# A change to a kernel

A Trainium2 kernel in Tile. Each change is traced through the code before it is run; then its result is given, and at the end why.

## The inputs

From the reference program:

~~~python
D_MODEL = 1024
BATCH = 1
SEQ = 512
DEPTH = 1
POOL_WINDOWS = (2, 4, 8, 16)
POOL_GROUPS = len(POOL_WINDOWS)
POOL_WIDTH = D_MODEL // 2
POOL_GW = POOL_WIDTH // POOL_GROUPS
N_HEADS = 16
HEAD_DIM = 64
N_KV_GROUPS = 2
HPG = N_HEADS // N_KV_GROUPS
NSA_WIDTH = N_HEADS * HEAD_DIM
KV_WIDTH = N_KV_GROUPS * HEAD_DIM
CMP_LEN = 32
CMP_STRIDE = 16
CMP_HIDDEN = 256
SEL_BLOCK = 64
N_SEL = 16
WINDOW = 512
Q_BLOCK = 64
SEL_BONUS = 1e4
NEG_INF = -1e30
ROPE_THETA = 10000.0
D_FF = 4 * D_MODEL
RMS_EPS = 1e-6
IN_SIZES = (POOL_WIDTH, NSA_WIDTH, KV_WIDTH, KV_WIDTH, KV_WIDTH, KV_WIDTH, KV_WIDTH, KV_WIDTH, 3 * N_HEADS, 2 * D_MODEL)
N_IN = sum(IN_SIZES)
IN_SPLITS = tuple(int(v) for v in np.cumsum(IN_SIZES)[:-1])
kernel_name = 'hybrid_pool_nsa_gated_trunk'
_drawn_inputs = setup_inputs
def setup_inputs(seed: int = 0) -> dict:
    key = jax.random.key(seed)
    ks = jax.random.split(key, 20)
    f32 = jnp.float32
    def nrm(k, shape, fan_in):
        return jax.random.normal(k, shape, f32) * (fan_in ** -0.5)
    return {
        'x': jax.random.normal(ks[0], (BATCH, SEQ, D_MODEL), f32),
        'norm_mix': 1.0 + 0.05 * jax.random.normal(ks[1], (DEPTH, D_MODEL), f32),
        'w_in': nrm(ks[2], (DEPTH, D_MODEL, N_IN), D_MODEL),
        'w_pool': nrm(ks[3], (DEPTH, POOL_GROUPS, POOL_GW, POOL_GW), POOL_GW),
        'pool_scale': 1.0 + 0.1 * jax.random.normal(ks[4], (DEPTH, POOL_WIDTH), f32),
        'pe_k': 0.1 * jax.random.normal(ks[5], (DEPTH, CMP_LEN, HEAD_DIM), f32),
        'pe_v': 0.1 * jax.random.normal(ks[6], (DEPTH, CMP_LEN, HEAD_DIM), f32),
        'w_ck1': nrm(ks[7], (DEPTH, CMP_LEN * HEAD_DIM, CMP_HIDDEN), CMP_LEN * HEAD_DIM),
        'w_ck2': nrm(ks[8], (DEPTH, CMP_HIDDEN, HEAD_DIM), CMP_HIDDEN),
        'w_cv1': nrm(ks[9], (DEPTH, CMP_LEN * HEAD_DIM, CMP_HIDDEN), CMP_LEN * HEAD_DIM),
        'w_cv2': nrm(ks[10], (DEPTH, CMP_HIDDEN, HEAD_DIM), CMP_HIDDEN),
        'w_proj_pool': nrm(ks[11], (DEPTH, POOL_WIDTH, D_MODEL), POOL_WIDTH),
        'w_proj_nsa': nrm(ks[12], (DEPTH, NSA_WIDTH, D_MODEL), NSA_WIDTH),
        'w_out': nrm(ks[13], (DEPTH, D_MODEL, D_MODEL), D_MODEL),
        'norm_mlp': 1.0 + 0.05 * jax.random.normal(ks[14], (DEPTH, D_MODEL), f32),
        'w_ff1': nrm(ks[15], (DEPTH, D_MODEL, D_FF), D_MODEL),
        'w_ff2': nrm(ks[16], (DEPTH, D_FF, D_MODEL), D_FF),
        'norm_final': 1.0 + 0.05 * jax.random.normal(ks[17], (D_MODEL,), f32),
    }
def setup_inputs(seed=0):
    import zlib
    import numpy as np
    out = dict(_drawn_inputs(seed))
    spreads = {}
    factors = {'pe_k': 8.0, 'pe_v': 3.605}
    for name, (base, spread) in spreads.items():
        noise = np.random.default_rng([zlib.crc32(name.encode()), seed]).standard_normal(out[name].shape)
        drawn = base * np.exp(spread * noise) if base else spread * noise
        out[name] = __import__('jax').numpy.asarray(drawn.astype(out[name].dtype))
    for name, factor in factors.items():
        out[name] = (out[name] * factor).astype(out[name].dtype)
    return out
~~~

## The kernel

This version passes the check below. Parts that the changes do not touch are left out, as marked.

~~~python
from collections import deque
from contextlib import ExitStack
import numpy as np
import concourse.bacc as bacc
import concourse.bass as bass
import concourse.tile as tile
from concourse import mybir
from concourse._compat import with_exitstack
from concourse.bass_utils import run_bass_kernel_spmd
from concourse.masks import make_identity
F32 = mybir.dt.float32
FR = mybir.dt.float32r
AF = mybir.ActivationFunctionType
ALU = mybir.AluOpType
AX = mybir.AxisListType
D = 1024
S = 512
DFF = 4096
NH = 16
NPAIR = NH // 2
DH = 64
NT = S // 128
S_BANKS, T_BANKS, F_BANKS = 3, 2, 2
LAG, PLAG = 4, 2
P_BUFS, PT_BUFS = 5, 3
CMP_AT = 3
BIG = 1e30
EPS = 1e-6
C_COS, C_SIN, C_MASK, C_COSC, C_SINC, C_RC, C_VAL, C_CM = 0, 512, 1024, 1536, 1568, 1600, 1616, 1620
N_CST = 1620 + 128
# ... lines 31 to 35 left out
    def tables(pos):
        ang = (inv[p % (DH // 2)][:, None] * pos.astype(np.float32)[None, :]).astype(np.float32)
        return np.cos(ang).astype(np.float32), (np.sin(ang).astype(np.float32) * sign)
# ... lines 39 to 51 left out
def trunk(ctx: ExitStack, tc: tile.TileContext, A, out):
    nc = tc.nc
    PE, ACT, DVE, POOL = nc.tensor, nc.scalar, nc.vector, nc.gpsimd
    PSUM = bass.MemoryType.PSUM
    def pool(name, **kw):
        return tc.tile_pool(name=name, bufs=1, reuse_waits="tile", **kw)
# ... lines 58 to 61 left out
    w_pp, w_pn, w_o = A["w_proj_pool"][0], A["w_proj_nsa"][0], A["w_out"][0]
    w_f1, w_f2 = A["w_ff1"][0], A["w_ff2"][0]
    cp = ctx.enter_context(pool("const"))
    wp = ctx.enter_context(pool("weights"))
    ident = cp.tile([128, 128], F32, name="ident")
    eps_t = cp.tile([128, 1], F32, name="eps_t")
    R1 = cp.tile([128, 8, S], FR, name="R1")
    R2 = cp.tile([128, 8, S], FR, name="R2")
    MA = cp.tile([128, 8, S], F32, name="MA")
    GB = cp.tile([128, 8, S], F32, name="GB")
    GBf = GB.rearrange("p j t -> p (j t)")
    WL, LD = [], []
    RAW = 4
    def add_w(key, ap):
        WL.append((key, len(LD)))
        LD.append((ap, None))
    def cols(w, c0, n=128):
        return w[:, c0:c0 + n].rearrange("(k p) c -> p k c", p=128)
    def add_cols(key, w, c0):
        add_w(key, [(cols(w, c0), 0)])
    def add_rows(key, w, r0, c0):
        add_w(key, [(w[r0:r0 + 256, c0:c0 + 512].rearrange("(k p) c -> p k c", p=128), 0)])
    def add_key(k):
        i = int(k[-1]) if k[-1].isdigit() else None
        if k in IN_COLS:
            add_cols(k, w_in, IN_COLS[k])
        elif k[:2] in ("wk", "wv"):
            w = A["w_c" + k[1] + "1"][0]
            add_w(k, [(w[512 * i:512 * i + 512, :].rearrange("(k p) c -> p k c", p=128), 0)])
        elif k[0] == "V":
            k0, k1 = ((0, 3), (3, 6), (6, 8))[i]
            wv = w_in[k0 * 128:k1 * 128, :].rearrange("(k p) c -> p k c", p=128)
            add_w(k, [(wv[:, :, 1920:2048], 0), (wv[:, :, 2176:2352], 128)])
        elif k == "wpool":
            add_w(k, [(w_pool.rearrange("g c d -> c g d"), 0)])
        elif k[:2] == "pp":
            add_w(k, [(w_pp[:, 256 * i:256 * i + 256].rearrange("(k p) c -> p k c", p=128), 0)])
        else:
            c0 = {"u": 0, "q": 512, "ga": 2352, "gb": 3376}[k[:-1]]
            add_cols(k, w_in, c0 + 128 * i)
    IN_COLS = {"ck": 1536, "cv": 1664, "ks": 1792, "kw": 2048}
    P1 = ("ck ks u0 wk0 wk1 u1 wk2 u2 kw wk3 cv V0 V1 V2 wv0 u3 wv1 q0 wv2 wpool ga0 ga1 wv3 ga2 q1 "
          "ga3 ga4 ga5 q2 ga6 ga7 pp0 pp1 pp2 pp3").split()
    FILL2 = "gb0 q3 q4 q5 gb1 gb2 q6 gb3 q7 gb4 gb5 gb6 gb7".split()
    for k in P1 + FILL2:
        add_key(k)
    for j in range(8):
        add_cols(f"pn{j}", w_pn, 128 * j)
    for h in range(2):
        for i in range(4):
            add_rows(f"wo{h}{i}", w_o, 256 * i, 512 * h)
    GROUPS = {}
    FIRST = ("A11", "A12"), ("S1", "S3", "S2"), ("A22", "S4")
    IN_TURN = ("A11", "S2", "S3", "S1", "A12", "A22", "S4")
    def add_group(c, g):
        c0 = 1024 * c + 512 * g
        GROUPS[c, g] = {"raw": {}, "at": {}}
        for q in ("11", "21", "22", "12"):
            r0, o = 512 * (int(q[1]) - 1), c0 + 256 * (int(q[0]) - 1)
            GROUPS[c, g]["at"][q] = len(LD)
            LD.append(([(w_f1[r0:r0 + 512, o:o + 256].rearrange("(k p) c -> p k c", p=128), 0)], (c, g, q)))
    for c in range(4):
        for g in range(2):
            add_group(c, g)
        if c == 0:
            order = [(g, o) for os in FIRST[:1] for o in os for g in range(2)]
            order += [(g, o) for os in FIRST[1:] for g in range(2) for o in os]
        else:
            order = [(g, o) for g in range(2) for o in IN_TURN]
        for g, o in order:
            WL.append((f"{o}{c}{g}", (c, g, o)))
        for h in range(2):
            for i in range(4):
                add_rows(f"f2{c}{h}{i}", w_f2, 1024 * c + 256 * i, 512 * h)
    dest = {}
    raws, hls = {}, {}
    st = {"load": 0, "prep": 0, "use": 0, "kept": 0}
    spare, slots_hl = [], []
    def emit_load():
        i = st["load"]
        if i >= len(LD):
            return False
        segs, quarter = LD[i]
        a = segs[0][0].shape[1]
        b = sum(s.shape[2] for s, _ in segs)
        assert a * b <= 1024
        if quarter is None and not strassen_on() or st["kept"] < RAW:
            st["kept"] += strassen_on()
            t = wp.tile([128, 1024], F32, tag="raw", bufs=RAW, name=f"raw{i}")
        elif spare:
            t = spare.pop(0)
        else:
            return False
        st["load"] += 1
        v = t[:, :a * b].rearrange("p (a b) -> p a b", a=a)
        for s, o in segs:
            nc.sync.dma_start(v[:, :, o:o + s.shape[2]], s)
        if quarter is None:
            raws[i] = (t, a, b)
        else:
            GROUPS[quarter[:2]]["raw"][quarter[2]] = t
        return True
    def strassen_on():
        return st["load"] >= GROUPS[0, 0]["at"]["11"]
    def give_back(*tiles):
        spare.extend(tiles)
        while spare and strassen_on() and emit_load():
            pass
    part = {}
    mode = {"pool": False, "first": True}
    def slot_of(i):
        if not isinstance(WL[i][1], int) or st["kept"]:
            n = len(slots_hl)
            if n < 2:
                slots_hl.append([wp.tile([128, 1024], FR, tag=f"w{e}", bufs=2, name=f"w{e}{i}") for e in "hl"])
            else:
                slots_hl.append(slots_hl.pop(0))
            return slots_hl[-1]
        return [wp.tile([128, 1024], FR, tag=f"w{e}", bufs=2, name=f"w{e}{i}") for e in "hl"]
    def group_steps(i):
        c, g, o = WL[i][1]
        G = GROUPS[c, g]
        while len(G["raw"]) < 4:
            assert emit_load()
        r = G["raw"]
        sm = GBf[:, 1024 + 1024 * g:2048 + 1024 * g]
        src = {"A11": r["11"], "A12": r["12"], "A22": r["22"], "S1": sm, "S2": r["11"], "S3": r["21"], "S4": r["12"]}[o]
        h, l = slot_of(i)
        ACT.activation(h, src, AF.Copy)
        yield
        DVE.tensor_tensor(l, src, h.bitcast(F32), op=ALU.subtract)
        if o == "A11":
            yield
            DVE.tensor_tensor(sm, r["21"], r["22"], op=ALU.add)
            yield
            DVE.tensor_tensor(r["21"], r["11"], r["21"], op=ALU.subtract)
            yield
            DVE.tensor_tensor(r["11"], sm, r["11"], op=ALU.subtract)
        elif o == "A12":
            yield
            DVE.tensor_tensor(r["12"], r["12"], r["11"], op=ALU.subtract)
        G["done"] = G.get("done", "") + o
        dead = {"S3": "21", "A22": "22", "S4": "12"}.get(o)
        if o in ("A12", "S2") and "A12" in G["done"] and "S2" in G["done"]:
            dead = "11"
        hls[i] = tuple(x.rearrange("p (a b) -> p a b", a=4) for x in (h, l))
        if dead:
            give_back(r[dead])
    def emit_prep_half():
        i = st["prep"]
        if i >= len(WL):
            return
        if not isinstance(WL[i][1], int):
            if "gen" not in part:
                part["gen"] = group_steps(i)
            if next(part["gen"], True):
                part.clear()
                st["prep"] += 1
            return
        at = WL[i][1]
        if "h" not in part:
            while st["load"] <= at:
                assert emit_load()
            if WL[i][0] in dest:
                h, l = dest[WL[i][0]][:2]
            else:
                h, l = slot_of(i)
            part.update(h=h, l=l, half=0)
        h, l = part["h"], part["l"]
        t, a, b = raws[at]
        n = a * b
        cut = (a // 2) * b
        sl = slice(0, cut) if part["half"] == 0 else slice(cut, n)
        if sl.stop > sl.start:
            if mode["first"]:
                POOL.tensor_scalar(h[:, sl], t[:, sl], 1.0, 1.0, op0=ALU.mult, op1=ALU.mult)
            else:
                ACT.activation(h[:, sl], t[:, sl], AF.Copy)
            eng = POOL if mode["first"] or part["half"] and mode["pool"] else DVE
            eng.tensor_tensor(l[:, sl], t[:, sl], h[:, sl].bitcast(F32), op=ALU.subtract)
        if part["half"] == 0:
            part["half"] = 1
            return
        part.clear()
        st["prep"] += 1
        raws.pop(at)
        if st["load"] > RAW + GROUPS[0, 0]["at"]["11"]:
            give_back(t)
        else:
            emit_load()
            if st["kept"] == RAW:
                give_back()
        hls[i] = (h[:, :n].rearrange("p (a b) -> p a b", a=a), l[:, :n].rearrange("p (a b) -> p a b", a=a))
    def ahead():
        i = st["prep"]
        if i >= len(WL) or i > st["use"] + 3:
            return
        if st["kept"] and WL[i][0] not in dest:
            if sum(WL[j][0] not in dest for j in range(st["use"] - 1, i)) < max(2, len(slots_hl)):
                emit_prep_half()
            return
        place = dest.get(WL[i][0], (None, None, "ring"))[2]
        if any(dest.get(WL[j][0], (None, None, "ring"))[2] == place for j in range(st["use"], i)):
            return
        emit_prep_half()
    def use(key):
        i = st["use"]
        st["use"] += 1
        assert WL[i][0] == key, (WL[i][0], key)
        while st["prep"] <= i:
            emit_prep_half()
        return hls.pop(i)
    def mms(ps, prods, first=True, last=True):
        n = len(prods)
        for j, (a, b) in enumerate(prods):
            PE.matmul(ps, a, b, start=first and j == 0, stop=last and j == n - 1, skip_group_check=True)
    def split_products(aH, aL, bH, bL):
        return [(aH, bH), (aH, bL), (aL, bH)]
    def pieces(ps, prods, k=4):
        n = len(prods)
        step = (n + k - 1) // k
        for s in range(0, n, step):
            e = min(n, s + step)
            mms(ps, prods[s:e], first=s == 0, last=e == n)
            ahead()
            yield
    side = deque()
    def step_side():
        for _ in range(len(side)):
            g = side.popleft()
            try:
                next(g)
                side.append(g)
            except StopIteration:
                pass
    def drain_side():
        while side:
            step_side()
    def run(gen):
        for _ in gen:
            step_side()
    hT = (R1, R2)
    f_banks = [2]
    def fm_products(wH, wL, xT, sub=0, nk=8, tok=slice(0, S)):
        prods = []
        for k in range(nk):
            prods += split_products(wH[:, k, 128 * sub:128 * sub + 128], wL[:, k, 128 * sub:128 * sub + 128],
                                    xT[0][:, k, tok], xT[1][:, k, tok])
        return prods
    def fm_halves(keys, psp, posts, tag, xT):
        ws, ps = [], []
        for h in range(2):
            tok = slice(256 * h, 256 * h + 256)
            for i, k in enumerate(keys):
                if h == 0:
                    ws.append(use(k))
                    ps.append(psp.tile([128, S], F32, tag=tag[0], bufs=tag[1], name="psF"))
                prods = fm_products(ws[i][0], ws[i][1], xT, tok=tok)
                for j, (a, b) in enumerate(prods):
                    PE.matmul(ps[i][:, tok], a, b, start=h == 0 and j == 0, stop=h == 1 and j == len(prods) - 1,
                              skip_group_check=True)
                    if j % 12 == 11:
                        ahead()
                        step_side()
                if h == 1:
                    r = posts[i](ps[i])
                    if r is not None:
                        side.append(r)
                yield
    def fm(key, psp, post, xT=hT, sub=0, nk=8):
        wH, wL = use(key) if isinstance(key, str) else key
        ps = psp.tile([128, S], F32, tag="F", bufs=f_banks[0], name="psF")
        yield from pieces(ps, fm_products(wH, wL, xT, sub, nk))
        r = post(ps)
        if r is not None:
            next(r)
            side.append(r)
    def bcast(v, n):
        return bass.AP(tensor=v.tensor, offset=v.offset, ap=[[0, 128], [1, n]])
    POOL.memset(eps_t, EPS)
    tick = cp.tile([128, 1], F32, name="tick")
    ACT.activation(tick, eps_t, AF.Sqrt)
    op = ctx.enter_context(pool("op"))
    oT = op.tile([128, 8, S], F32, name="oT")
    oTf = oT.rearrange("p j t -> p (j t)")
    at = ExitStack()
    ap = at.enter_context(pool("att"))
    cst = ap.tile([128, N_CST], F32, name="cst")
    KH = [ap.tile([128, 4, 2, 128], FR, name=f"KH{g}") for g in range(2)]
    KL = [ap.tile([128, 4, 2, 128], FR, name=f"KL{g}") for g in range(2)]
    VV = ap.tile([128, 4, 2, 2, 128], FR, name="VV")
    GT = ap.tile([128, NT, 48], F32, name="GT")
    KC = [ap.tile([128, 64], FR, name=f"KC{g}") for g in range(2)]
    VC = [[ap.tile([128, 128], FR, name=f"VC{g}{o}") for o in range(2)] for g in range(2)]
    PC = ap.tile([128, NT, 2, 64], FR, name="PC")
# ... lines 357 to 362 left out
    grow = p0.tile([1, D], F32, name="grow")
    ones = p0.tile([1, 128], F32, name="ones")
    gB = p0.tile([128, D], F32, name="gB0")
    xt = [p0.tile([128, D], F32, name=f"x{i}") for i in range(NT)]
# ... lines 367 to 382 left out
    identR = cp.tile([128, 128], FR, name="identR")
    DVE.tensor_copy(identR, ident)
    POOL.memset(ones, 1.0)
    psg = [ps1.tile([128, 512], F32, tag="M", bufs=2, name="psM") for _ in range(2)]
    for h in range(2):
        PE.matmul(psg[h], ones, grow[:, 512 * h:512 * h + 512], start=True, stop=True)
        DVE.tensor_copy(gB[:, 512 * h:512 * h + 512], psg[h])
    rr = [p0.tile([128, 3], F32, name=f"r{i}") for i in range(NT)]
    trs = {}
    def sums0(i):
        junk = p0.tile([128, D], F32, tag="junk", bufs=1, name="junk")
        ACT.activation(junk, xt[i], AF.Square, accum_out=rr[i][:, 0:1])
        ACT.activation(rr[i][:, 1:2], rr[i][:, 0:1], AF.Sqrt, bias=eps_t, scale=1.0 / D)
        DVE.reciprocal(rr[i][:, 2:3], rr[i][:, 1:2])
        for h in range(2):
            c = slice(512 * h, 512 * h + 512)
            DVE.scalar_tensor_tensor(xt[i][:, c], xt[i][:, c], rr[i][:, 2:3], gB[:, c], op0=ALU.mult, op1=ALU.mult)
    def turn0(i):
        trs[i] = []
        for a in range(2):
            pt = ps1.tile([128, 4, 128], F32, tag="V", bufs=4, name="psTr")
            for k in range(4):
                PE.transpose(pt[:, k, :], xt[i][:, 512 * a + 128 * k:512 * a + 128 * k + 128], ident)
            trs[i].append(pt)
    def evac0(i):
        sl = slice(128 * i, 128 * i + 128)
        for a in range(2):
            ks = slice(4 * a, 4 * a + 4)
            ACT.activation(hT[0][:, ks, sl], trs[i][a], AF.Copy)
            DVE.tensor_tensor(hT[1][:, ks, sl], trs[i][a], hT[0][:, ks, sl].bitcast(F32), op=ALU.subtract)
    sums0(0)
    sums0(1)
# ... lines 415 to 436 left out
    for r in VC:
        for v in r:
            POOL.memset(v.bitcast(F32), 0.0)
    scored = {"pairs": 0, "rope": 0}
    last_exp = []
    def rope(ps, scale, done, after=0):
        assert not scored["rope"]
        scored["rope"] = 1
        xr = ap.tile([128, S], F32, tag="rx", bufs=1, name="rx")
        sw = ap.tile([128, S], F32, tag="rs", bufs=1, name="rs")
        ACT.activation(xr, ps, AF.Copy, scale=scale)
        for b in range(4):
            a = b ^ 1
            nc.sync.dma_start(sw[32 * b:32 * b + 32, :], xr[32 * a:32 * a + 32, :])
        yield
        eng = POOL if mode["pool"] else DVE
        hs = [slice(0, S // 2), slice(S // 2, S)]
        for c in hs:
# ... lines 455 to 460 left out
        for c in hs:
            yield
            DVE.tensor_tensor(xr[:, c], xr[:, c], sw[:, c], op=ALU.add)
        while scored["pairs"] < after:
            yield
        for _ in done(xr):
            yield
        scored["rope"] = 0
    def k_done(br):
        def done(k):
            for g in range(2):
                r = [slice(64 * h, 64 * h + 64) for h in range(2)]
                src = k[r[g], :].rearrange("p (a b) -> p a b", a=4)
                for h in range(2):
                    ACT.activation(KH[g][r[h], :, br, :], src, AF.Copy)
                yield
                DVE.tensor_tensor(KL[g][r[g], :, br, :], src, KH[g][r[g], :, br, :].bitcast(F32), op=ALU.subtract)
                yield
                ACT.activation(KL[g][r[1 - g], :, br, :], KL[g][r[g], :, br, :].bitcast(F32), AF.Copy)
        return done
    Q = {}
    def q_done(p):
        def done(q):
            t = ap.tile([128, 2, S], FR, tag="Q", bufs=3, name="Q")
            ACT.activation(t[0:64, 0, :], q[0:64, :], AF.Copy)
            ACT.activation(t[64:128, 1, :], q[64:128, :], AF.Copy)
            yield
            DVE.tensor_tensor(t[64:128, 0, :], q[0:64, :], t[0:64, 0, :].bitcast(F32), op=ALU.subtract)
            yield
            DVE.tensor_tensor(t[0:64, 1, :], q[64:128, :], t[64:128, 1, :].bitcast(F32), op=ALU.subtract)
            Q[p] = t
        return done
    with ExitStack() as c1:
        p1 = c1.enter_context(pool("p1"))
        w2d = p1.tile([128, 2, 2, 128], F32, name="w2d")
# ... lines 496 to 500 left out
        pec = p1.tile([128, 36], F32, name="pec")
        wkt = [p1.tile([128, 1024], FR, name=f"wkt{e}") for e in range(2)]
# ... lines 503 to 505 left out
        def cmp_first(kv):
            def post(ps):
# ... lines 508 to 519 left out
                t = p1.tile([128, 16, 128], FR, tag="cA", bufs=1, name="cA")
# ... lines 521 to 526 left out
        def cmp_mlp1(kv, i):
            if i == 0:
                cps[kv] = ps1.tile([128, 256], F32, tag="V", bufs=4, name="psC1")
# ... lines 530 to 540 left out
        def cmp_rest(kv, ps):
# ... lines 542 to 562 left out
            pt = ps1.tile([128, 2, 64], F32, tag="M", bufs=2, name="psM")
            for i in range(2):
                PE.transpose(pt[:, i, :], b[:, 128 * i:128 * i + 128], ident[0:64, 0:64])
            gt = p1.tile([128, 2, 64], F32, tag="cg", bufs=2, name="cg")
# ... lines 567 to 569 left out
            pm = ps1.tile([128, 2, 64], F32, tag="M", bufs=2, name="psM")
            if kv == "k":
# ... lines 572 to 576 left out
                kk = p1.tile([128, 2, 64], F32, name="kk")
# ... lines 578 to 599 left out
        wpl = [p1.tile([128, 4, 128], FR, name=f"wpl{e}") for e in range(2)]
# ... lines 601 to 603 left out
        yd = [p1.tile([128, 4, S], FR, name=f"yd{e}") for e in range(2)]
# ... lines 605 to 631 left out
        def project_v():
            psv = [ps1.tile([128, 304], F32, tag="V", bufs=4, name=f"psV{i}") for i in range(NT)]
# ... lines 634 to 652 left out
        def pool_out(g):
            ps = ps1.tile([128, S], F32, tag="F", bufs=2, name="psF")
            mms(ps, split_products(wpl[0][:, g, :], wpl[1][:, g, :], yd[0][:, g, :], yd[1][:, g, :]))
            sc = pec[:, 32 + g:33 + g]
            ACT.activation(yd[0][:, g, :], ps, AF.Copy, scale=sc)
            DVE.scalar_tensor_tensor(yd[1][:, g, :], ps, sc, yd[0][:, g, :].bitcast(F32), op0=ALU.mult,
                                     op1=ALU.subtract)
        first_posts += [cmp_first("k"), lambda ps: rope(ps, -0.125, k_done(0))]
        next(first)
        pr = ps1.tile([128, 36], F32, tag="F", bufs=2, name="psF")
# ... lines 663 to 683 left out
                def post(ps, j=i):
                    ACT.activation(MA[:, j, :], ps, AF.Sigmoid)
# ... lines 686 to 691 left out
                    def post(ps, jj=2 * i + e):
                        DVE.tensor_tensor(MA[:, jj, :], ps, MA[:, jj, :], op=ALU.mult)
# ... lines 694 to 696 left out
    OT = hT
    def merge(j, ps):
        DVE.tensor_tensor(GB[:, j, :], ps, GB[:, j, :], op=ALU.mult)
        DVE.tensor_tensor(GB[:, j, :], GB[:, j, :], MA[:, j, :], op=ALU.add)
    with ExitStack() as c2:
        p2 = c2.enter_context(pool("p2"))
        ps2 = c2.enter_context(pool("ps2", space=PSUM))
        def fill2():
# ... lines 705 to 711 left out
                    def post(ps, i=i):
                        ACT.activation(GB[:, i, :], ps, AF.Copy)
# ... lines 714 to 716 left out
            early[0] = use("pn0") + (ps2.tile([128, S], F32, tag="F", bufs=F_BANKS, name="psF"),)
# ... lines 718 to 726 left out
        def split_ready():
            while free and ready:
                p, half = ready.pop(0)
                c = slice(256 * half, 256 * half + 256)
                ACT.activation(OT[0][:, p, c], oT[:, p, c], AF.Copy)
                DVE.tensor_tensor(OT[1][:, p, c], oT[:, p, c], OT[0][:, p, c].bitcast(F32), op=ALU.subtract)
                split.add((p, half))
        def proj_k(w, k):
            mms(w[2], split_products(w[0][:, k, :], w[1][:, k, :], OT[0][:, k, :], OT[1][:, k, :]),
                first=k == 0, last=k == 7)
# ... lines 737 to 740 left out
        def fill(n=1):
            for _ in range(n):
                if next(filler, True):
                    return False
                fdone[0] += 1
            return True
        PTc = {}
        def cmp_scores(p):
            g = p // 4
            ps = ps2.tile([128, NT, 2, 64], F32, tag="S", bufs=S_BANKS, name="psC")
# ... lines 751 to 754 left out
            w = p2.tile([128, NT, 2, 64], F32, tag="cw", bufs=1, name="cw")
            s8 = p2.tile([128, 3, 8], F32, tag="c8", bufs=1, name="c8")
# ... lines 757 to 782 left out
            pt = ps2.tile([128, S], F32, tag="T", bufs=T_BANKS, name="psT")
# ... lines 784 to 786 left out
            t = p2.tile([128, S], FR, tag="pc", bufs=1, name="pc")
            ACT.activation(t, pt, AF.Copy)
            PTc[p] = t
        slots = []
# ... lines 791 to 798 left out
        live = {}
        PT = {}
        O = {}
        def score_pe(i):
# ... lines 803 to 805 left out
            ps = ps2.tile([128, S], F32, tag="S", bufs=S_BANKS, name="psS")
# ... lines 807 to 814 left out
        def blocks(i):
            p, half, br, qb, h = slots[i]
            nb = qb + 1
            if half == 0:
                return [(b, 128 * nb * b, nb) for b in range(2)]
            return [(br, 0, nb)]
        def smax(i):
            p, half, br, qb, h = slots[i]
            ps = live[i]
            sm = p2.tile([128, 3, 2], F32, tag="sm", bufs=6, name="sm")
            P = p2.tile([128, S], F32, tag="P", bufs=P_BUFS, name="P")
            for e, (b, o, nb) in enumerate(blocks(i)):
# ... lines 827 to 832 left out
                DVE.tensor_tensor_reduce(out=P[:, o:o + n].rearrange("p (a c) -> p a c", c=128), in0=s, in1=m,
                                         scale=1.0, scalar=3e38, op0=ALU.add, op1=ALU.min,
                                         accum_out=sm[:, 0, e:e + 1])
            live[i] = (ps, sm, P)
        def expo(i):
            p, half, br, qb, h = slots[i]
            ps, sm, P = live[i]
            for e, (b, o, nb) in enumerate(blocks(i)):
                c = P[:, o:o + 128 * nb]
                last_exp[:] = [ACT.activation(c, c, AF.Exp, bias=sm[:, 0, e:e + 1], scale=-1.0,
                                              accum_out=sm[:, 1, e:e + 1])]
        def weight(i):
            p, half, br, qb, h = slots[i]
            ps, sm, P = live[i]
            head = 2 * p + h
            bl = blocks(i)
            nb_ = len(bl)
            c = 3 * head + 1 + bl[0][0]
            DVE.reciprocal(sm[:, 2, 0:nb_], sm[:, 1, 0:nb_])
            for e, (b, o, nb) in enumerate(bl):
                n = 128 * nb
                POOL.tensor_scalar(P[:, o:o + n], P[:, o:o + n], sm[:, 2, e:e + 1], GT[:, qb, c + e:c + e + 1],
                                   op0=ALU.mult, op1=ALU.mult)
        def pt_tile(i):
            p, half, br, qb, h = slots[i]
            key = (p, br, qb)
            if key not in PT:
                PT[key] = [p2.tile([128, 4, 2, 128], FR, tag=f"PT{e}", bufs=PT_BUFS, name="PT") for e in range(2)]
            return PT[key]
        def turn_pe(i):
            p, half, br, qb, h = slots[i]
            ps, sm, P = live[i]
            n = sum(b[2] for b in blocks(i))
            pt = ps2.tile([128, S], F32, tag="T", bufs=T_BANKS, name="psT")
            for j in range(n):
                PE.transpose(pt[:, 128 * j:128 * j + 128], P[:, 128 * j:128 * j + 128], ident)
            live[i] = (pt, n)
        def turn_views(i):
            h = slots[i][4]
            pt, n = live[i]
            tH, tL = pt_tile(i)
            return pt[:, 0:128 * n].rearrange("p (a c) -> p a c", c=128), tH[:, 0:n, h, :], tL[:, 0:n, h, :]
        def turn_hi(i):
            src, dH, dL = turn_views(i)
            ACT.activation(dH, src, AF.Copy)
        def turn_lo(i):
            src, dH, dL = turn_views(i)
            DVE.tensor_tensor(dL, src, dH.bitcast(F32), op=ALU.subtract)
            live.pop(i)
        def pv(i):
            p, half, br, qb, h = slots[i]
            g = p // 4
            if (p, half) not in O:
                O[p, half] = [ps2.tile([128, 2, 2, 128], F32, tag="O", bufs=1, name="psO"), 2 if half == 0 else 4]
# ... lines 887 to 893 left out
            tH, tL = PT.pop((p, br, qb))
            kbs = [(b, k) for b in ((0, 1) if br is None else (br,)) for k in range(qb + 1)]
            for j, (b, k) in enumerate(kbs):
                for t in (tH, tL):
                    PE.matmul(ps[:, qb % 2, :, :], VV[:, k, b, g, :], t[:, j, :, :], start=False,
                              stop=last and j == len(kbs) - 1 and t is tL, skip_group_check=True)
            return last
        def o_evac(p, half):
            ps = O.pop((p, half))[0]
            t = p2.tile([64, 2, 2, 128], F32, tag="ot", bufs=1, name="ot")
            ACT.activation(t, ps[64:128], AF.Copy)
            for h in range(2):
                DVE.tensor_tensor(oT[64 * h:64 * h + 64, p, 256 * half:256 * half + 256].rearrange(
                    "p (q c) -> p q c", q=2), ps[0:64, :, h, :], t[:, :, h, :], op=ALU.add)
            ready.append((p, half))
            split_ready()
        side.append(cmp_scores(0))
        while 0 not in PTc:
            fill()
            step_side()
# ... lines 914 to 916 left out
        after = deque()
        score_pe(0)
        for i in range(n + LAG + PLAG):
            if i < n:
                p = slots[i][0]
                if i % 12 == 3 and p + 1 < NPAIR:
                    while p + 1 not in Q:
                        fill()
                        step_side()
                if i % 12 == CMP_AT and p + 1 < NPAIR:
                    side.append(cmp_scores(p + 1))
            if i + 1 < n:
                score_pe(i + 1)
# ... lines 930 to 942 left out
            want = done0 + (total - done0) * (i + 1) // (n + LAG + PLAG)
            while fdone[0] < want and fill():
                pass
            if i < 5:
                fill()
            j = t - PLAG
            if 0 <= j < n and j % 2 == 1 and pv(j):
                o_evac(*slots[j][0:2])
        for _ in filler:
            pass
        drain_side()
        early[1] = use("pn1") + (ps2.tile([128, S], F32, tag="F", bufs=F_BANKS, name="psF"),)
# ... lines 955 to 964 left out
        merge(1, early[1][2])
    at.close()
    give_back(*(oTf[:, 1024 * i:1024 * i + 1024] for i in range(4)))
    p3 = ctx.enter_context(pool("p3"))
    ps3 = ctx.enter_context(pool("ps3", space=PSUM))
    X1 = [p3.tile([128, D], F32, name=f"x1_{t}") for t in range(NT)]
    gB = p3.tile([128, D], F32, name="gB1")
    sq = p3.tile([128, NT, 8], F32, name="sq")
# ... lines 973 to 975 left out
    def bank():
        return ps3.tile([128, S], F32, tag="B", bufs=8, name="psB")
    def fm3(key, post, xT):
        wH, wL = use(key)
        ps = bank()
        for _ in pieces(ps, fm_products(wH, wL, xT)):
            step_side()
        post(ps)
    def tm3(key, half, aT, post):
        ps = [bank() for _ in range(NT)]
        for i in range(4):
            wH, wL = use(f"{key}{half}{i}")
            for t in range(NT):
                sl = slice(128 * t, 128 * t + 128)
                prods = []
                for k in range(2):
                    prods += split_products(aT[0][:, 2 * i + k, sl], aT[1][:, 2 * i + k, sl], wH[:, k, :], wL[:, k, :])
                mms(ps[t], prods, first=i == 0, last=i == 3)
                ahead()
# ... lines 995 to 997 left out
    def tm3_resident(key, half, aT, post, parts=None):
        ws = [use(f"{key}{half}{i}") for i in range(4)]
        for t in range(NT):
            sl = slice(128 * t, 128 * t + 128)
            n = 256 if parts and t == NT - 1 else 512
            for c in range(0, 512, n):
                ps = bank()[:, 0:n]
                prods = []
                for k in range(8):
                    wH, wL = ws[k // 2]
                    prods += split_products(aT[0][:, k, sl], aT[1][:, k, sl], wH[:, k % 2, c:c + n],
                                            wL[:, k % 2, c:c + n])
                for _ in pieces(ps, prods):
                    step_side()
                if n == 512:
                    post(t, ps)
                else:
                    parts(c, ps)
    def keep(keys, tiles):
        for i, k in enumerate(keys):
            dest[k] = [t.rearrange("p k c -> p (k c)")[:, 1024 * i:1024 * i + 1024] for t in tiles] + [k]
    p4 = ctx.enter_context(pool("p4"))
    MAf = MA.rearrange("p j t -> p (j t)")
    def quarter(f, i):
        return f[:, 1024 * i:1024 * i + 1024].rearrange("p (k t) -> p k t", k=4)
    XQ = {b: quarter(MAf, i) for i, b in enumerate(("11", "12", "21", "22"))}
    XT = quarter(GBf, 0)
    turned = [0]
    Rf = [R.rearrange("p j t -> p (j t)") for R in (R1, R2)]
    XB = {b: [quarter(f, i) for f in Rf] for i, b in enumerate(("11", "21", "22", "T1"))}
    def add_x(t, h, ps):
        DVE.tensor_tensor(X1[t][:, 512 * h:512 * h + 512], ps, X1[t][:, 512 * h:512 * h + 512], op=ALU.add)
    def square_sum(t, h):
        junk = p4.tile([128, 512], F32, tag="junk", bufs=1, name="junk")
        ACT.activation(junk, X1[t][:, 512 * h:512 * h + 512], AF.Square, accum_out=sq[:, t, h:h + 1])
        if h == 0:
            DVE.tensor_scalar(sq[:, t, 2:3], sq[:, t, 0:1], 1.0 / D, EPS, op0=ALU.mult, op1=ALU.add)
    def normed(t, out_t):
        ACT.activation(sq[:, t, 3:4], sq[:, t, 1:2], AF.Sqrt, bias=sq[:, t, 2:3], scale=1.0 / D)
        DVE.reciprocal(sq[:, t, 4:5], sq[:, t, 3:4])
        for h in range(2):
            c = slice(512 * h, 512 * h + 512)
            DVE.scalar_tensor_tensor(out_t[:, c], X1[t][:, c], sq[:, t, 4:5], gB[:, c], op0=ALU.mult, op1=ALU.mult)
    with ExitStack() as c3:
        q3 = c3.enter_context(pool("q3"))
        mT = (q3.tile([128, 8, S], FR, name="mH"), q3.tile([128, 8, S], FR, name="mL"))
        W1 = (q3.tile([128, 8, S], FR, name="W1H"), q3.tile([128, 8, S], FR, name="W1L"))
        keep([f"wo1{i}" for i in range(4)], W1)
        ACT.activation(tick, GB[:, 7, 0:1], AF.Sqrt)
        def split_m(j):
            ACT.activation(mT[0][:, j, :], GB[:, j, :], AF.Copy)
            DVE.tensor_tensor(mT[1][:, j, :], GB[:, j, :], mT[0][:, j, :].bitcast(F32), op=ALU.subtract)
        split_m(0)
        split_m(1)
        for j in range(2, 8):
            def post(ps, j=j):
                merge(j, ps)
                split_m(j)
            fm3(f"pn{j}", post, OT)
        def post0(t, ps):
            add_x(t, 0, ps)
            square_sum(t, 0)
        tm3("wo", 0, mT, post0)
        def to_fm(t):
            xs = q3.tile([128, D], F32, tag="xs", bufs=1, name="xs")
# ... lines 1063 to 1065 left out
            for _ in range(5):
                yield
            th, sl = t // 2, slice(128 * (t % 2), 128 * (t % 2) + 128)
            for a in range(2):
                pt = bank()
                for k in range(4):
                    PE.transpose(pt[:, 128 * k:128 * k + 128], xs[:, 512 * a + 128 * k:512 * a + 128 * k + 128], ident)
                src = pt[:, :].rearrange("p (k c) -> p k c", k=4)
                b = f"{a + 1}{th + 1}"
                if b != "12":
                    ACT.activation(XB[b][0][:, :, sl], src, AF.Copy)
                ACT.activation(XQ[b][:, :, sl], src, AF.Copy)
                if b != "12":
                    DVE.tensor_tensor(XB[b][1][:, :, sl], src, XB[b][0][:, :, sl].bitcast(F32), op=ALU.subtract)
                yield
            if th == 0:
                return
            for o, d, x, y in (("T1", XT, XQ["12"], XQ["11"]), ("T3", XQ["12"], XQ["22"], XQ["12"]),
                               ("T2", XQ["11"], XQ["22"], XT), ("T4", XQ["21"], XQ["21"], XQ["11"])):
                DVE.tensor_tensor(d[:, :, sl], x[:, :, sl], y[:, :, sl], op=ALU.subtract)
                ACT.activation(XB[o][0][:, :, sl], d[:, :, sl], AF.Copy)
                yield
                DVE.tensor_tensor(XB[o][1][:, :, sl], d[:, :, sl], XB[o][0][:, :, sl].bitcast(F32), op=ALU.subtract)
            turned[0] += t == 3
        PS1 = {}
        def post1(t, ps):
            PS1[t] = ps
            g = to_fm(t)
            next(g)
            side.append(g)
        tm3_resident("wo", 1, mT, post1)
    a4 = ctx.enter_context(pool("a4"))
    for b in ("T2", "T3", "T4"):
        XB[b] = [a4.tile([128, 4, 256], FR, name=f"x{b}{e}") for e in "HL"]
    slots_hl.insert(0, [a4.tile([128, 1024], FR, name=f"w3{e}") for e in "hl"])
    def pair(f, i):
        return f[:, 512 * i:512 * i + 512]
    def product(ps, key, x, first):
        w, n = use(key), 0
        for f in range(2):
            for k in range(4):
                for u, v in ((0, 0), (0, 1), (1, 0)):
                    PE.matmul(ps[:, 256 * f:256 * f + 256], w[u][:, k, 128 * f:128 * f + 128], XB[x][v][:, k, :],
                              start=first and n == 0, stop=n == 23, skip_group_check=True)
                    n += 1
                    if n % 6 == 0:
                        ahead()
                        step_side()
    class Group:
        def __init__(self, c, g, aT):
            self.c, self.g, self.aT = c, g, aT
            self.s = pair(GBf, 6 + g)
            self.u2, self.u3, self.c21 = pair(MAf, 6 + g), pair(MAf, g), pair(MAf, 2 + g)
            self.ps, self.done = {}, set()
        def pe(self, o):
            key = f"{o}{self.c}{self.g}"
            while o in self.NEEDS and self.NEEDS[o] not in self.done:
                step_side()
            if not self.done:
                side.append(self.main())
            if o in self.X:
                name, x = self.X[o]
                self.ps[name] = bank()
                product(self.ps[name], key, x, True)
            else:
                name, x, f, th = self.Y[o]
                product(self.ps[name], key, x, False)
                side.append(self.last(name, f, th))
            self.done.add(o)
        NEEDS = {"A12": "s", "A22": "u3", "S4": "u2"}
        X = {"A11": ("a", "11"), "S2": ("b", "T2"), "S3": ("c", "T3"), "S1": ("d", "T1")}
        Y = {"A12": ("a", "21", 0, 0), "A22": ("c", "T4", 1, 0), "S4": ("d", "22", 0, 1)}
        def main(self):
            while "A11" not in self.done:
                yield
            ACT.activation(self.s, self.ps["a"], AF.Copy)
            self.done.add("s")
            while "S2" not in self.done:
                yield
            yield
            DVE.tensor_tensor(self.u2, self.ps["b"], self.s, op=ALU.add)
            while "S3" not in self.done:
                yield
            yield
            DVE.tensor_tensor(self.u3, self.ps["c"], self.u2, op=ALU.add)
            self.done.add("u3")
            while "S1" not in self.done:
                yield
            yield
            DVE.tensor_tensor(self.u3, self.ps["d"], self.u3, op=ALU.add)
            self.done.add("u2")
            yield from self.act(self.u3, 1, 1)
        def last(self, name, f, th):
            yield
            if name == "a":
                yield from self.act(self.ps["a"], f, th)
                return
            to = {"c": self.c21, "d": self.u2}[name]
            DVE.tensor_tensor(to, self.ps[name], self.u2, op=ALU.add)
            yield from self.act(to, f, th)
        def act(self, src, f, th):
            yield
            r = p4.tile([128, 512], F32, tag="r", bufs=2, name="r")
            ACT.activation(r, src, AF.Relu)
            ACT.activation(r, r, AF.Square)
            hi, lo = (x[:, 4 * self.g + 2 * f:4 * self.g + 2 * f + 2, 256 * th:256 * th + 256] for x in self.aT)
            r = r.rearrange("p (f t) -> p f t", f=2)
            ACT.activation(hi, r, AF.Copy)
            yield
            yield
            DVE.tensor_tensor(lo, r, hi.bitcast(F32), op=ALU.subtract)
    mode["pool"] = False
    for c in range(4):
        aT = [a4.tile([128, 8, S], FR, tag=f"a{e}", bufs=1, name="aT") for e in range(2)]
        gs = [Group(c, g, aT) for g in range(2)]
        if c == 0:
            for o in FIRST[0]:
                for g in gs:
                    g.pe(o)
            while not turned[0]:
                step_side()
            nc.sync.dma_start(gB, bcast(A["norm_final"], D))
            for os in FIRST[1:]:
                for g in gs:
                    for o in os:
                        g.pe(o)
        else:
            for g in gs:
                for o in IN_TURN:
                    g.pe(o)
        drain_side()
        if c < 3:
            for h in range(2):
                tm3(f"f2{c}", h, aT, lambda t, ps, h=h: add_x(t, h, ps))
        else:
            def post0(t, ps):
                add_x(t, 0, ps)
                square_sum(t, 0)
            def post1(t, ps):
                add_x(t, 1, ps)
                square_sum(t, 1)
                o = MA[:, 2 * t:2 * t + 2, :].rearrange("p j c -> p (j c)")
                normed(t, o)
                nc.sync.dma_start(out_d[128 * t:128 * t + 128, :], o)
            last = NT - 1
            o = MA[:, 2 * last:2 * last + 2, :].rearrange("p j c -> p (j c)")
            def parts(c, ps):
                x = X1[last][:, 512 + c:768 + c]
                DVE.tensor_tensor(x, ps, x, op=ALU.add)
                junk = p4.tile([128, 512], F32, tag="junk", bufs=1, name="junk")
                ACT.activation(junk[:, 0:256], x, AF.Square, accum_out=sq[:, last, 1:2])
                if c == 0:
                    POOL.tensor_tensor(o[:, 0:512], X1[last][:, 0:512], gB[:, 0:512], op=ALU.mult)
                    DVE.tensor_scalar(sq[:, last, 2:3], sq[:, last, 1:2], 1.0 / D, sq[:, last, 2:3], op0=ALU.mult,
                                      op1=ALU.add)
                    return
                ACT.activation(sq[:, last, 3:4], sq[:, last, 1:2], AF.Sqrt, bias=sq[:, last, 2:3], scale=1.0 / D)
                DVE.reciprocal(sq[:, last, 4:5], sq[:, last, 3:4])
                ACT.activation(o[:, 0:512], o[:, 0:512], AF.Copy, scale=sq[:, last, 4:5])
                DVE.scalar_tensor_tensor(o[:, 512:], X1[last][:, 512:], sq[:, last, 4:5], gB[:, 512:], op0=ALU.mult,
                                         op1=ALU.mult)
# ... lines 1227 to 1231 left out
NAMES = ["x", "norm_mix", "w_in", "w_pool", "pool_scale", "pe_k", "pe_v", "w_ck1", "w_ck2", "w_cv1", "w_cv2",
         "w_proj_pool", "w_proj_nsa", "w_out", "norm_mlp", "w_ff1", "w_ff2", "norm_final"]
def kernel(**inputs):
    arrays = {n: np.ascontiguousarray(np.asarray(inputs[n])) for n in NAMES}
    arrays["cst"] = shape_constants()
    nc = bacc.Bacc("TRN2", target_bir_lowering=False, num_devices=1)
    A = {n: nc.dram_tensor(n, v.shape, mybir.dt.from_np(v.dtype), kind="ExternalInput").ap()
         for n, v in arrays.items()}
    out = nc.dram_tensor("out_0_dram", (1, S, D), F32, kind="ExternalOutput").ap()
    with tile.TileContext(nc) as tc:
        trunk(tc, A, out)
    nc.compile()
    r = run_bass_kernel_spmd(nc, [arrays], core_ids=[0])
    return r.results[0]["out_0_dram"]
~~~

## The check

Each version is built for the chip and then run in the instruction-level simulator with its race detector on. The run must end, and the outputs must be finite and agree with the reference within bounds. A version can fail by a data race, a semaphore race, a deadlock, NaN or inf, wrong values, a read of memory that it has not written, or a refusal by the build. The simulator fills memory that was never written with NaN and refuses most reads of bytes that still belong to an earlier tile. Tile gives a tile its slot at its first write; tiles of one tag take their slots in the order in which the code first writes them, while other ready work may be reordered; a deadlock over slots is found when the kernel is built.

## Change 1, to the kernel above

~~~diff
--- before.py
+++ after.py
@@ -112,14 +112,15 @@
             add_rows(f"wo{h}{i}", w_o, 256 * i, 512 * h)
     GROUPS = {}
     FIRST = ("A11", "A12"), ("S1", "S3", "S2"), ("A22", "S4")
-    IN_TURN = ("A11", "S2", "S3", "S1", "A12", "A22", "S4")
+    IN_TURN = ("A11", "S1", "S3", "S2", "A12", "A22", "S4")
     def add_group(c, g):
         c0 = 1024 * c + 512 * g
-        GROUPS[c, g] = {"raw": {}, "at": {}}
-        for q in ("11", "21", "22", "12"):
+        GROUPS[c, g] = {"raw": {}, "at": {}, "of": {}, "summed": ""}
+        for q in ("21", "11", "12", "22"):
             r0, o = 512 * (int(q[1]) - 1), c0 + 256 * (int(q[0]) - 1)
             GROUPS[c, g]["at"][q] = len(LD)
-            LD.append(([(w_f1[r0:r0 + 512, o:o + 256].rearrange("(k p) c -> p k c", p=128), 0)], (c, g, q)))
+            GROUPS[c, g]["of"][q] = w_f1[r0:r0 + 512, o:o + 256].rearrange("(k p) c -> p k c", p=128)
+            LD.append(([(GROUPS[c, g]["of"][q], 0)], (c, g, q)))
     for c in range(4):
         for g in range(2):
             add_group(c, g)
@@ -162,7 +163,7 @@
             GROUPS[quarter[:2]]["raw"][quarter[2]] = t
         return True
     def strassen_on():
-        return st["load"] >= GROUPS[0, 0]["at"]["11"]
+        return st["load"] >= GROUPS[0, 0]["at"]["21"]
     def give_back(*tiles):
         spare.extend(tiles)
         while spare and strassen_on() and emit_load():
@@ -178,35 +179,35 @@
                 slots_hl.append(slots_hl.pop(0))
             return slots_hl[-1]
         return [wp.tile([128, 1024], FR, tag=f"w{e}", bufs=2, name=f"w{e}{i}") for e in "hl"]
+    def add_onto(c, g, to, q):
+        G = GROUPS[c, g]
+        POOL.dma_start(G["raw"][to].rearrange("p (k c) -> p k c", k=4), G["of"][q], accum_op=ALU.add)
+    def first_sum(c, g):
+        if (c, g) in GROUPS and "21" in GROUPS[c, g]["raw"] and not GROUPS[c, g]["summed"]:
+            GROUPS[c, g]["summed"] = "S1"
+            add_onto(c, g, "21", "22")
     def group_steps(i):
         c, g, o = WL[i][1]
         G = GROUPS[c, g]
         while len(G["raw"]) < 4:
             assert emit_load()
         r = G["raw"]
-        sm = GBf[:, 1024 + 1024 * g:2048 + 1024 * g]
-        src = {"A11": r["11"], "A12": r["12"], "A22": r["22"], "S1": sm, "S2": r["11"], "S3": r["21"], "S4": r["12"]}[o]
+        first_sum(c, g)
+        q = {"A11": "11", "S3": "11", "A12": "12", "A22": "22"}.get(o, "21")
+        src = r[q]
         h, l = slot_of(i)
         ACT.activation(h, src, AF.Copy)
         yield
         DVE.tensor_tensor(l, src, h.bitcast(F32), op=ALU.subtract)
-        if o == "A11":
-            yield
-            DVE.tensor_tensor(sm, r["21"], r["22"], op=ALU.add)
-            yield
-            DVE.tensor_tensor(r["21"], r["11"], r["21"], op=ALU.subtract)
-            yield
-            DVE.tensor_tensor(r["11"], sm, r["11"], op=ALU.subtract)
-        elif o == "A12":
-            yield
-            DVE.tensor_tensor(r["12"], r["12"], r["11"], op=ALU.subtract)
-        G["done"] = G.get("done", "") + o
-        dead = {"S3": "21", "A22": "22", "S4": "12"}.get(o)
-        if o in ("A12", "S2") and "A12" in G["done"] and "S2" in G["done"]:
-            dead = "11"
         hls[i] = tuple(x.rearrange("p (a b) -> p a b", a=4) for x in (h, l))
-        if dead:
-            give_back(r[dead])
+        more = {"A11": ("11", "21"), "S1": ("21", "11"), "S2": ("21", "12")}.get(o)
+        if more:
+            yield
+            add_onto(c, g, *more)
+        else:
+            give_back(src)
+        if o == "A22":
+            first_sum(c + g, 1 - g)
     def emit_prep_half():
         i = st["prep"]
         if i >= len(WL):
@@ -245,7 +246,9 @@
         part.clear()
         st["prep"] += 1
         raws.pop(at)
-        if st["load"] > RAW + GROUPS[0, 0]["at"]["11"]:
+        if WL[i][0][:2] == "f2" and WL[i][0][3:] == "12":
+            first_sum(int(WL[i][0][2]) + 1, 0)
+        if st["load"] > RAW + GROUPS[0, 0]["at"]["21"]:
             give_back(t)
         else:
             emit_load()
@@ -1080,9 +1083,9 @@
                 yield
             if th == 0:
                 return
-            for o, d, x, y in (("T1", XT, XQ["12"], XQ["11"]), ("T3", XQ["12"], XQ["22"], XQ["12"]),
-                               ("T2", XQ["11"], XQ["22"], XT), ("T4", XQ["21"], XQ["21"], XQ["11"])):
-                DVE.tensor_tensor(d[:, :, sl], x[:, :, sl], y[:, :, sl], op=ALU.subtract)
+            for o, d, x, y in (("T1", XT, XQ["11"], XQ["12"]), ("T3", XQ["12"], XQ["22"], XQ["12"]),
+                               ("T2", XQ["11"], XQ["22"], XT), ("T4", XQ["21"], XQ["11"], XQ["21"])):
+                DVE.tensor_tensor(d[:, :, sl], x[:, :, sl], y[:, :, sl], op=ALU.add if o == "T2" else ALU.subtract)
                 ACT.activation(XB[o][0][:, :, sl], d[:, :, sl], AF.Copy)
                 yield
                 DVE.tensor_tensor(XB[o][1][:, :, sl], d[:, :, sl], XB[o][0][:, :, sl].bitcast(F32), op=ALU.subtract)
@@ -1143,7 +1146,7 @@
             while "S2" not in self.done:
                 yield
             yield
-            DVE.tensor_tensor(self.u2, self.ps["b"], self.s, op=ALU.add)
+            DVE.tensor_tensor(self.u2, self.s, self.ps["b"], op=ALU.subtract)
             while "S3" not in self.done:
                 yield
             yield
@@ -1166,7 +1169,7 @@
         def act(self, src, f, th):
             yield
             r = p4.tile([128, 512], F32, tag="r", bufs=2, name="r")
-            ACT.activation(r, src, AF.Relu)
+            ACT.activation(r, src, AF.Relu, scale=-1.0 if f else 1.0)
             ACT.activation(r, r, AF.Square)
             hi, lo = (x[:, 4 * self.g + 2 * f:4 * self.g + 2 * f + 2, 256 * th:256 * th + 256] for x in self.aT)
             r = r.rearrange("p (f t) -> p f t", f=2)
~~~

### Trace

1. The hunks, in order.
 - `IN_TURN` becomes A11, S1, S3, S2, A12, A22, S4. The quarter load order becomes 21, 11, 12, 22, and `of` (DRAM views) and `summed` are added.
 - `strassen_on` tests `at["21"]`.
 - `add_onto` and `first_sum` are added: accumulating DMAs on the Pool queue, from `w_f1` onto a raw tile.
 - `group_steps` loses the three DVE sums and the S4 subtract. `sm` in GBf is no longer used, and sources and give-backs change.
 - `emit_prep_half` calls `first_sum` after the piece `f2{c}12`, and its threshold now uses `at["21"]`.
 - T1 and T4 change sign, and T2 becomes an add.
 - `u2 = s - ps["b"]`, and Relu gets scale -1 when f is 1.

2. Contents of the raw tiles. `first_sum` makes r21 = A21+A22, read as S1. After A11, `("11","21")` makes r11 = A11+A21, read as S3. After S1, `("21","11")` makes r21 = A11+A21+A22, read as S2. After S2, `("21","12")` adds A12, giving S4. A12 and A22 come from their own tiles. Addends come from DRAM through `G["of"][q]`, so a freed r12 or r11 cannot spoil a later sum.

3. Does the algebra still give the products? The old scheme had S1=A21+A22, S2=S1-A11, S3=A11-A21, S4=A12-S2, T1=X12-X11, T2=X22-T1, T3=X22-X12 and T4=X21-T2. Put A21'=-A21 and A22'=-A22 in it.
 - S1' = -(A21+A22), so new S1 times X11-X12 equals S1'·T1.
 - S2' = -(A11+A21+A22), so S2'·T2 is minus the new product. `self.s, self.ps["b"], op=ALU.subtract` supplies that sign.
 - S3' = A11+A21 is the new S3, and T3 is unchanged.
 - S4' = A12+A11+A21+A22 is the new S4.
 - A22'(X21-T2) = A22(T2-X21).
 Output block 2 therefore comes out negated and block 1 comes out plain.

4. Are the T operands those, despite the in-place writes? T1 writes XT = XQ11-XQ12. T3 overwrites XQ12 with XQ22-XQ12. T2 writes XQ11 = XQ22+XT = X22-X12+X11, which is the old T2. T4 writes XQ21 = XQ11-XQ21 = T2-X21. XQ11 is last read as X11 by T1, so nothing is overwritten early.

5. Are the negated outputs exactly those with f=1? `act(self.u3, 1, 1)` is C22. Y for A22 has f=1 (C21), while A12 and S4 have f=0. Bank d accumulates S1'·T1 and then S4'·X22, both unsigned. Bank c accumulates S3·T3 and then A22'·T4', and u2 is added. Relu(-1·x) restores block 2, and Square follows. The signs agree.

6. Order of the generators under the new `IN_TURN`. `main` waits for S2, then S3, then S1. With S1 and S3 already done it passes through u2, u3 and then the d sum after S2. A22 waits on "u3", whose instruction reads bank c before A22 accumulates into it. S4 waits on "u2", set after bank d was read. Group 0 already used S1, S3, S2 in `FIRST`. Four banks per group and 8 buffers give no new hold: each bank's reader depends only on earlier PE work.

7. Buffer counts: can `assert emit_load()` fire? At `st["kept"] == 4` four raw tiles hold group (0,0), and `give_back()` puts the four `oTf` pieces under group (0,1), making 8. The c=0 frees are A12 g0, A12 g1, S3 g0, S3 g1, A22 and S4 of g0, then A22 and S4 of g1. Each loads one f2 piece, 8 in all. The eight f2 preps free eight tiles, which load (1,0) and (1,1). In c=1, g0 frees 11, 12, 22, 21 and so does g1, again eight. c=3 ends with LD exhausted, where `emit_load` returns False inside `give_back` only. Four quarters are present at every group step.

8. Is each tile freed once, after its last sum? `more` holds A11, S1, S2; the others call `give_back(src)`. A12 gives 12, S3 gives 11, A22 gives 22, S4 gives 21. For r11 the last sum precedes S3. For r21 the last sum precedes S4. None is freed twice.

9. Is `first_sum` always before S1 and only once? For (0,0) and (0,1) it runs in `group_steps` at A11. After `f2012` is prepped, seven f2 pieces have been taken and six given back, so all of (1,0) is loaded, "21" first. The call adds A22 onto it and sets `summed`. After A22 of (1,0), `first_sum(1, 1)` finds its tile loaded. After A22 of (1,1), `first_sum(2, 0)` finds no "21" and does nothing. `(4, 0)` is not in GROUPS. No double addition arises.

10. Is the accumulate ordered with its neighbours? The destination was written by an SP DMA and read by ACT and DVE. The Trainium skill's DMA page warns that an accumulate reads its destination and writes it later, and that only the completion semaphore orders two DMAs. Here each `add_onto` names the same tile as the load, the h copy, the l subtract and the later S reads, so Tile records the write after them and before the next readers. No two accumulates on one tile lack an edge: both write that tile. Reuse through `spare` keeps the same tile object or `oTf` slice, so the next load also waits.

11. Is the DMA legal? The DMA page gives accumulate to SWDGE, issued from GpSimd, which is `POOL.dma_start`. Both sides are float32, so there is no cast. The destination view is [128,4,256] with partitions in dim 0, and the source is `(k p) c -> p k c`, the same shape. Each destination element is named once. The runs are 1 KiB.

12. Can the Pool queue block something it depends on? In this phase its other printed work is the final `POOL.tensor_tensor` under `parts`. An accumulate waits for a load and for ACT/DVE reads, and those wait on w slots freed by earlier PE products and on earlier reads of and accumulates onto the same tile. Attention's `weight` calls lie before the strassen phase, so there is no cycle.

13. Generator protocol. `next(part["gen"], True)` gives None at each yield, so A11, S1 and S2 take three calls and the rest two. `use` loops until `st["prep"]` advances, and `hls[i]` is set by then. `slot_of` is untouched.

14. New operands on other engines. The subtract reads one PSUM input and one SBUF input, and ACT takes an immediate scale. The GBf region at 1024..3071 just goes unused. SBUF allocation does not grow.

15. Forecast. Parts of `to_fm` and `tm3` are left out and carry no changed line. The riskiest new access is the accumulate onto r21 between S1's reads and S2's reads. It is closed by `add_onto` writing the same `G["raw"][to]` tile that Tile tracks. Signs, buffer counts and sum order all hold, so the version should pass. What remains is how the builder treats accumulating DMAs.

Verdict before the run: it passes the check (chance of passing: 88 in 100).

### Result

The version passed the check. It also gave the right result on a Trainium2 chip.

## Why change 1 passed

A near version deadlocked:

~~~text
DeadlockException: Deadlock detected!
Tile raw68_4998 (needed by I-4999, InstDMACopy from kernel.py::159) is waiting for a slot of tag 'raw' of pool 'weights' (bufs=4); all of that tag's slots are held by raw64_4907, raw65_4929, raw66_4955, raw67_4965.
If the tiles on a line above must be live at the same time, raise bufs= for their tag or give some of them another tag.
  line 1244, in kernel: with tile.TileContext(nc) as tc:
~~~

From that version to this one:

~~~diff
--- before.py
+++ after.py
@@ -164,5 +164,5 @@
         return True
     def strassen_on():
-        return st["load"] >= GROUPS[0, 0]["at"]["11"]
+        return st["load"] >= GROUPS[0, 0]["at"]["21"]
     def give_back(*tiles):
         spare.extend(tiles)
@@ -249,5 +249,5 @@
         if WL[i][0][:2] == "f2" and WL[i][0][3:] == "12":
             first_sum(int(WL[i][0][2]) + 1, 0)
-        if st["load"] > RAW + GROUPS[0, 0]["at"]["11"]:
+        if st["load"] > RAW + GROUPS[0, 0]["at"]["21"]:
             give_back(t)
         else:
~~~

The easiest place to break was the switch from the `raw` ring to the `spare` tiles. The new order `("21", "11", "12", "22")` makes "21" the first quarter of a group. Before it stand 35 pieces of `P1`, 13 of `FILL2`, 8 `pn` and 8 `wo`, so `at["21"]` is 64 and `at["11"]` is 65.

`emit_load` runs `st["kept"] += strassen_on()` before it raises `st["load"]`. With `at["21"]`, loads 64 to 67 bring `kept` to 4, and load 68 must come from `spare`, which holds the four `oTf` pieces.

With `at["11"]`, load 64 is not counted. `kept` is 3 at load 68, and `st["kept"] < RAW` asks the ring for a fifth tile. The message shows this: `raw68` waits while `raw64` to `raw67` hold all four slots. Those are the quarters of group (0,0), kept for the weight steps and then reused through `spare`.

The second differing line moves the test for `give_back(t)` from load above 69, in the near version, to load above 68. No run shows that line alone. The deciding rule comes from the code: the start index must name the first quarter loaded, and the ring has `bufs=RAW`, 4. The message confirms it.

The trace in hindsight. The forecast was right. Step 7 came nearest to the cause: "At `st["kept"] == 4` four raw tiles hold group (0,0)", with `oTf` under group (0,1). It took that state as given. Neither it nor a later step worked out that `at["21"]` is 64, or tested the two changed comparisons listed in step 1. The passed check settles the doubt in step 15 about the builder and accumulating DMAs, and the chip result supports the signs of steps 3 to 5 for this input. Step 10 rested on assumed tracking of the accumulate's read and write, and step 15 set aside the left-out parts of `to_fm` and `tm3`.

To carry over. When a change reorders loads whose index starts a new buffer regime, recompute every comparison with that index, and count the tiles taken from the ring up to the first load after the switch.
